# A change to a kernel

A Trainium2 kernel in raw Bass. Each change is traced through the code before it is run; then its result is given, and at the end why.

## The inputs

From the reference program:

~~~python
D_MODEL = 1024
BATCH = 1
SEQ = 1024
DEPTH = 1
D_ATT = D_MODEL // 2
D_SSM = D_MODEL - D_ATT
HEAD_DIM = 64
ATT_HEADS = D_ATT // HEAD_DIM
ATT_KV_HEADS = 2
GQA = ATT_HEADS // ATT_KV_HEADS
KV_DIM = ATT_KV_HEADS * HEAD_DIM
L_CMP = 32
CMP_STRIDE = 16
L_SLC = 64
TOP_N = 8
WIN = 256
QBLK = 128
FORCE_SCORE = 1.0e4
NEG_INF = -1.0e30
SSM_HEAD_DIM = 64
SSM_HEADS = D_SSM // SSM_HEAD_DIM
SSM_GROUPS = 2
HEADS_PER_GROUP = SSM_HEADS // SSM_GROUPS
D_STATE = 128
CONV_W = 4
SSD_CHUNK = 128
D_CONV = D_SSM + 2 * SSM_GROUPS * D_STATE
N_EGROUPS = 4
EXPERTS_PER_GROUP = 4
N_EXPERTS = N_EGROUPS * EXPERTS_PER_GROUP
TOP_K_INNER = 2
D_EXPERT = 256
SPLIT_SIZES = (D_ATT, KV_DIM, KV_DIM, KV_DIM, KV_DIM, KV_DIM, KV_DIM, ATT_HEADS * 3, D_SSM, D_CONV, SSM_HEADS)
D_IN = sum(SPLIT_SIZES)
EPS = 1e-6
kernel_name = "nsa_ssd_hymba_hiermoe_trunk"
~~~

The reference program's inputs, by name, type and shape:

~~~text
x: float32 [1, 1024, 1024]
attn_norm_w: float32 [1, 1024]
w_in: float32 [1, 1024, 2848]
q_norm_w: float32 [1, 64]
k_norm_w: float32 [1, 3, 64]
cmp_pe: float32 [1, 2, 32, 64]
cmp_w1: float32 [1, 2, 2048, 64]
cmp_w2: float32 [1, 2, 64, 64]
attn_out_norm_w: float32 [1, 512]
conv_w: float32 [1, 4, 1024]
conv_b: float32 [1, 1024]
dt_bias: float32 [1, 8]
A_log: float32 [1, 8]
D_skip: float32 [1, 8]
ssm_norm_w: float32 [1, 512]
w_out: float32 [1, 1024, 1024]
ffn_norm_w: float32 [1, 1024]
router_g_w: float32 [1, 1024, 4]
router_g_b: float32 [1, 4]
router_e_w: float32 [1, 1024, 16]
router_e_b: float32 [1, 16]
w_gate: float32 [1, 16, 1024, 256]
w_up: float32 [1, 16, 1024, 256]
w_down: float32 [1, 16, 256, 1024]
~~~

## The kernel

This version passes the check below. Parts that the changes do not touch are left out, as marked.

~~~python
from collections import namedtuple
from contextlib import ExitStack
import concourse.bass as bass
from concourse import mybir
F32 = mybir.dt.float32
BF16 = mybir.dt.bfloat16
I32 = mybir.dt.int32
ACT = mybir.ActivationFunctionType
ALU = mybir.AluOpType
AX = mybir.AxisListType
P = 128
D = 1024
S = 1024
NT = S // P
KD = D // P
HD = 64
NH = 8
NG = 2
GQ = NH // NG
BANK = 512
# ... lines 21 to 28 left out
SH = 8
EPS = 1e-6
NEG = -1.0e30
CMP_COLS = 64
# ... lines 33 to 53 left out
Z_HEAD = 4
def shape_constants():
# ... lines 56 to 75 left out
    rows = np.zeros((NG, CMP_COLS, HD + 17), np.float32)
# ... lines 77 to 82 left out
    rows = np.stack([valid & ~forced, np.where(forced, 1.0e4, np.where(valid, 0.0, -1.0))]).astype(np.float32)
# ... lines 84 to 94 left out
class Names:
    def __init__(self, nc, stack):
        self.nc, self.stack = nc, stack
    def sb(self, name, shape, dt=F32):
        return self.stack.enter_context(self.nc.sbuf_tensor(name, shape, dt))
    def ps(self, name, shape, dt=F32):
        return self.stack.enter_context(self.nc.psum_tensor(name, shape, dt))
    def sem(self, name):
        return self.stack.enter_context(self.nc.semaphore(name))
class Order:
    def __init__(self, engine, sem):
        self.engine, self.sem, self.n = engine, sem, 0
    def mark(self, ins):
        self.n += 1
        ins.then_inc(self.sem, 1)
    def wait(self):
        self.engine.wait_ge(self.sem, self.n)
    def done(self, ins):
        self.mark(ins)
        self.wait()
def build(nc, A, C, out, last="merge"):
    stack = ExitStack()
    with stack:
        N = Names(nc, stack)
        M = {}
# ... lines 120 to 125 left out
def setup_memory(nc, N, M, A, C):
# ... lines 127 to 137 left out
    M["head_rows"] = sb("head_rows", [P, 3, SH])
    M["tri"] = sb("tri", [P, P])
    M["gate_dt"] = sb("gate_dt", [P, NT, 32])
    M["big_u"] = sb("big_u", [P, KD * S])
# ... lines 142 to 162 left out
    M["ps"] = N.ps("ps", [P, 8, BANK])
    M["s_w_out"] = [N.sem("w_out_loaded0"), N.sem("w_out_loaded1")]
    M["dt_steps"] = N.sem("dt_steps")
    M["idx_ready"] = N.sem("slot_index")
    M["s_rows"] = [N.sem("slot_rows0"), N.sem("slot_rows1")]
    M["w_out_scaled"] = N.sem("w_out_scaled")
    M["w_out_sums"] = N.sem("w_out_sums")
    M["h_stored"] = N.sem("h_stored")
    M["s_expert"] = [N.sem(f"expert_loaded{r}") for r in range(RING)]
# ... lines 172 to 184 left out
    M["q_rows"] = N.sem("query_rows")
# ... lines 186 to 189 left out
    at = [0]
# ... lines 191 to 194 left out
        M[name] = view if dt == F32 else view.bitcast(dt)
# ... lines 196 to 228 left out
def project(nc, N, M, A, C, out):
    sem = N.sem
    x_in = M["misc"][:, 0:2048].rearrange("p (b n) -> p b n", b=2)
    xn1 = M["misc"][:, 2048:3072]
    uT = M["big_u"][:, :].rearrange("p (k t) -> p k t", k=KD)
# ... lines 234 to 244 left out
    ps, ident, vecT, qkT = M["ps"], M["ident"], M["vecT"], M["qkT"]
# ... lines 246 to 260 left out
    ord_act, ord_dve, ord_pool = sem("scalar_order1"), sem("vector_order1"), sem("pool_order1")
# ... lines 262 to 291 left out
    def w_sums(p):
        _, a12, a21, _ = w_quarters(p)
        rows = sums_odd if p % 2 else sums_even
# ... lines 295 to 302 left out
    with nc.Block() as block:
        @block.sync
        def _(sp):
# ... lines 306 to 309 left out
            def load_w(n):
# ... lines 311 to 320 left out
                for h in range(2):
                    sp.dma_start(wbuf[:, b, 4 * h:4 * h + 4, :],
                                 w_in[:, 4 * h:4 * h + 4, col:col + BANK]).then_inc(s_w[b], 16)
# ... lines 324 to 328 left out
            sp.dma_start(ident[:, :], C["ident"]).then_inc(s_const, 16)
# ... lines 330 to 344 left out
            for i, name in enumerate(("dt_bias", "A_log", "D_skip")):
                sp.dma_start(M["head_rows"][:, i, :], A[name][0].partition_broadcast(P)).then_inc(s_krows, 16)
            sp.dma_start(M["tri"][:, :], C["tri"]).then_inc(s_krows, 16)
            load_x_weights(0)
            load_w(KVB)
            sp.dma_start(M["behind_win"], C["behind_win"]).then_inc(s_tables, 16)
            sp.dma_start(M["behind"], C["behind"]).then_inc(s_tables, 16)
# ... lines 352 to 354 left out
            sp.dma_start(M["stage_mask"], C["mask_later"]).then_inc(s_stage, 16)
# ... lines 356 to 365 left out
            sp.dma_start(M["v_cmp"][:, 0:HD + 17], C["v_cmp_start"]).then_inc(s_small, 16)
            sp.dma_start(M["score_rows"], C["score_rows"].rearrange("p a b c -> p (a b c)")).then_inc(s_small, 16)
            sp.dma_start(M["before"], C["before"].partition_broadcast(P)).then_inc(s_small, 16)
            sp.dma_start(M["behind_cmp"], C["behind_cmp"].rearrange("p c n -> p (c n)")).then_inc(s_tables, 16)
# ... lines 370 to 512 left out
        def _(act):
# ... lines 514 to 552 left out
            def silu(m):
                act.wait_ge(conv_out, m + 1)
                nc.scalar.activation(conv[:, m, 3:3 + S], acc[:, m % 2, :], ACT.Silu).then_inc(conv_silu, 1)
# ... lines 556 to 573 left out
            for c in range(Z_HEAD):
# ... lines 575 to 577 left out
                if c == 1:
                    act.wait_ge(c_read, 2)
                    nc.scalar.activation(hid[:, :, 0:N_CMP], ps[:, 1, 0:NG * N_CMP].rearrange("e (g n) -> e g n", g=NG),
                                         ACT.Silu, bias=M["pe_bias"][:, 0:1]).then_inc(c_hid, 1)
# ... lines 582 to 636 left out
        def _(dve):
# ... lines 638 to 740 left out
            o.mark(nc.vector.tensor_copy(M["masksb"][:, :], M["stage_mask"]))
            o.mark(nc.vector.tensor_copy(M["identb"][:, :], ident[:, :]))
            dve.wait_ge(conv_silu, KD)
            for quarter in range(4):
                last = transpose_queries(nc, M, 0, quarter)
# ... lines 746 to 758 left out
Parts = namedtuple("Parts", "sync gpsimd tensor scalar vector")
AttReady = namedtuple("AttReady", "z_copied z_tiles rows_done")
CMP, WIN, SEL = range(3)
def attend_groups():
    groups = [(CMP, 0), (WIN, 0)]
    for c in range(NT):
        if c + 1 < NT:
            groups += [(CMP, c + 1), (WIN, c + 1)]
        groups += [(SEL, c)]
    return groups
def key_blocks(br, c):
    return {CMP: [0], WIN: list(range(max(0, c - 2), c + 1)), SEL: list(range(c + 1))}[br]
def score_slots(br, c):
    n = len(key_blocks(br, c))
# ... lines 773 to 779 stand in the diff
    keys = {WIN: M["k_win"], SEL: M["k_sel"]}
    vals = {WIN: M["v_win"], SEL: M["v_sel"]}
    behind_cmp = M["behind_cmp"].rearrange("p (c n) -> p c n", c=NT)
    key_hot = M["key_hot"]
    sel_bias = M["sel_bias"].rearrange("p (b q) -> p b q", b=2)
    uT = M["big_u"][:, :].rearrange("p (k t) -> p k t", k=KD)
    w_z = M["big_w"][:, KD * BANK:].rearrange("p (k n) -> p k n", k=KD)
# ... lines 787 to 790 left out
    by_head = lambda v: v.rearrange("p (g r d) -> p g r d", g=NG, r=GQ)
# ... lines 792 to 794 left out
    before = M["before"].rearrange("p (j i) -> p j i", j=N_BLK)
# ... lines 796 to 804 left out
    z_full, z_copied = sem("z_full"), sem("z_copied")
    rows_done = sem("attention_rows_done")
    ord_dve, ord_act = sem("vector_order2"), sem("scalar_order2")
    dt_sem, head_rows, tri, ones = M["dt_steps"], M["head_rows"], M["tri"], M["ones"]
# ... lines 809 to 812 left out
    J = len(slots)
    first_slot, last_slot = {}, {}
    for j, (gi, br, c, pairs) in enumerate(slots):
        first_slot.setdefault((br, c), j)
# ... lines 817 to 820 left out
    def columns(j):
        gi, br, c, pairs = slots[j]
        return CMP_COLS if br == CMP else len(key_blocks(br, c)) * P
    def place(j, i, g):
        n, pairs = columns(j), slots[j][3]
        if n * len(pairs) <= BANK:
            return ps[:, g, i * n:(i + 1) * n]
        if n <= BANK:
            return ps[:, 2 * i + g, 0:n]
        return ps[:, 2 * g:2 * g + 2, :].rearrange("p b n -> p (b n)")[:, 0:n]
    def weights(j, i, g):
        n = columns(j)
        at = (j % 2) * 2048 + (i * NG + g) * n
        return w_rows[:, at:at + n]
    def blocks_of(j):
        gi, br, c, pairs = slots[j]
        if br == CMP:
            return [(None, r, 0) for r in pairs]
        return [(g, r, b) for i, g, r in heads_of(j) for b in range(len(key_blocks(br, c)))]
    def banks_of(j):
# ... lines 841 to 847 stand in the diff
        copies_before.append(copies_before[-1] + len(banks_of(j)))
    sel_at = {first_slot[SEL, c] - 2: c for c in range(NT // 2, NT)}
    sel_count = {c: i + 1 for i, c in enumerate(sorted(sel_at.values()))}
    prep_at = first_slot[SEL, NT // 2]
    bank_users, copy_use, sel_use, prep_use = [], [], {}, None
    for j in range(J + 2):
        if 1 <= j <= J:
            for k in range(len(banks_of(j - 1))):
                copy_use.append(len(bank_users))
                bank_users.append((wT_done, len(copy_use)))
        if j in sel_at:
            sel_use[sel_at[j]] = len(bank_users)
            bank_users.append((sel_rows, sel_count[sel_at[j]]))
        if j == prep_at:
            prep_use = len(bank_users)
# ... lines 863 to 880 stand in the diff
        select_at[last_slot[CMP, c] + 3] = (c, (0,))
        select_at[last_slot[CMP, c] + 4] = (c, (1, 2))
    def sync(sp):
        sp.wait_ge(z_copied, NT - Z_HEAD)
        for k in range(KD // 2, KD):
            sp.dma_start(M["big_w"][:, k * D:(k + 1) * D], A["w_out"][0, k * P:(k + 1) * P, :]).then_inc(M["s_w_out"][1], 16)
    def tensor(pe):
# ... lines 888 to 891 left out
        def scores(j):
            gi, br, c, pairs = slots[j]
            if j == first_slot[br, c]:
                if br == CMP:
                    pe.wait_ge(q_rows, c + 1)
                elif br == SEL and c in sel_count:
# ... lines 898 to 908 stand in the diff
                        for g in range(NG):
                            rows = slice(g * 64, (g + 1) * 64)
                            nc.tensor.matmul(place(j, i, g)[:, at:at + w], sel_bias[rows, c % 2, :], key_hot[rows, at:at + w],
                                             start=True, stop=False)
                    for g in range(NG):
                        rows = slice(g * 64, (g + 1) * 64)
                        k0 = 0 if br == CMP else key_blocks(br, c)[0] * P + at
                        rhs = k_cmp[rows, :] if br == CMP else keys[br][rows, k0:k0 + w]
                        last = nc.tensor.matmul(place(j, i, g)[:, at:at + w], Q[rows, c % 4, r * P:(r + 1) * P], rhs,
                                                start=not chosen, stop=True)
                last.then_inc(scores_full, 1)
        def transposes(j, k):
# ... lines 921 to 924 left out
            for i in range(len(blocks)):
                at = (j % 2) * 2048 + k * BANK + i * P
                last = nc.tensor.transpose(ps[:, bank, i * P:(i + 1) * P], w_rows[:, at:at + P], ident[:, :])
            last.then_inc(wT_full, 1)
        def values(j, a, b):
            gi, br, c, pairs = slots[j]
            if a == 0:
                if j == first_slot[br, c] and gi >= 1:
# ... lines 933 to 935 left out
            w = HD + 17 if br == CMP else HD + 1
            for x in range(a, b):
                g, r, blk = blocks[x]
                if br == CMP:
                    for g in range(NG):
                        rows = slice(g * 64, (g + 1) * 64)
                        last = nc.tensor.matmul(ps[:, 6 + g, r * w:(r + 1) * w], weightsT(j, 0)[rows, x * P:(x + 1) * P],
                                                v_cmp[rows, 0:w], start=True, stop=True)
                    continue
                at = key_blocks(br, c)
                last = nc.tensor.matmul(ps[:, 6 + g, r * w:(r + 1) * w], weightsT(j, x // 4)[:, (x % 4) * P:(x % 4 + 1) * P],
                                        vals[br][:, at[blk], g, :], start=(blk == 0), stop=(blk == len(at) - 1))
# ... lines 948 to 958 left out
        def z_pieces(a, b):
            for i in range(a, b):
                c, k = Z_HEAD + i // KD, i % KD
                if k == 0 and c >= Z_HEAD + 2:
                    pe.wait_ge(z_copied, c - Z_HEAD - 1)
# ... lines 964 to 967 left out
        for j in range(J + 2):
# ... lines 969 to 973 left out
            if n_v and slots[j - 2][1] == CMP:
                values(j - 2, 0, n_v)
                v = n_v
            if j in piece_at:
                z_pieces(piece_at[j][0], piece_at[j][1])
            if j == J + 1:
                next_tensor(pe)
            for k in range(n_t):
# ... lines 982 to 985 left out
                if k == 0 and j in piece_at:
                    z_pieces(piece_at[j][1], piece_at[j][2])
                transposes(j - 1, k)
            if n_t == 0 and j in piece_at:
                z_pieces(piece_at[j][1], piece_at[j][2])
# ... lines 991 to 996 left out
    def scalar(act):
        o = Order(act, ord_act)
        nc.scalar.activation(M["sg"].rearrange("p (c n) -> p c n", c=NT), M["gate_dt"][:, :, 0:NGATE], ACT.Exp,
                             scale=-1.0).then_inc(gates_exp, 1)
        def exponentials(j):
            gi, br, c, pairs = slots[j]
            for x, (i, g, r) in enumerate(heads_of(j)):
                act.wait_ge(max_ready, heads_before[j] + x + 1)
                w, h = weights(j, i, g), g * GQ + r
# ... lines 1006 to 1013 left out
        for j in range(J + 1):
            if j >= 1:
                copy_weights(j - 1)
            if j < J:
                exponentials(j)
            for c in z_copy_at.get(j, ()):
                act.wait_ge(z_full, c - Z_HEAD + 1)
                nc.scalar.activation(z[:, c, :], ps[:, z_bank(c), :], ACT.Copy).then_inc(z_copied, 1)
            if j == last_slot[SEL, 2]:
                act.wait_ge(dt_sem, 2)
# ... lines 1024 to 1033 stand in the diff
            dve.wait_ge(gates_exp, 1)
            o.done(nc.vector.tensor_scalar(M["sg"], M["sg"], 1.0, None, ALU.add))
            o.done(nc.vector.reciprocal(M["sg"], M["sg"]))
        def queries(c, quarter):
            if quarter == 0 and c >= 4:
                dve.wait_ge(scores_full, pairs_before(last_slot[SEL, c - 4] + 1))
            last = transpose_queries(nc, M, c, quarter)
            if quarter == 3:
                last.then_inc(q_rows, 1)
        def pairs_before(j):
            return heads_before[j] // NG
        def scores_with_distance(j):
            gi, br, c, pairs = slots[j]
            n = columns(j)
            if br == CMP:
                table = behind_cmp[:, c, :]
            else:
                table = M["behind_win"][:, WIN_KEYS - n:] if br == WIN else M["behind"][:, S - n:]
            for i, g, r in heads_of(j):
                h = g * GQ + r
                if g == 0:
                    upto = len(pairs) if n * len(pairs) <= BANK else i + 1
# ... lines 1056 to 1059 left out
        def read_values(gi):
            br, c = groups[gi]
            dve.wait_ge(pv_done, last_slot[br, c] + 1)
            w = HD + 17 if br == CMP else HD + 1
            O = ps[:, 6:8, 0:GQ * w].rearrange("p g (r n) -> p g r n", r=GQ)
            dst, tmp = by_head(o_att[:, c, :]), by_head(M["o_tmp"])
            gate_at = {CMP: 0, SEL: 1, WIN: 2}[br]
            d, f = (v[:, br, :].rearrange("p (g r) -> p g r", g=NG) for v in (den, coef))
            if br == CMP:
# ... lines 1069 to 1073 left out
            fb = f.unsqueeze(3).broadcast_to([P, NG, GQ, HD])
            if br == CMP:
                if c >= NT // 2:
                    o.mark(nc.vector.tensor_tensor(imp_h.rearrange("p (g r j) -> p g r j", g=NG, r=GQ), O[:, :, :, HD + 1:w],
                                                   d.unsqueeze(3).broadcast_to([P, NG, GQ, N_BLK]), ALU.mult))
                o.done(nc.vector.tensor_tensor(dst, O[:, :, :, 0:HD], fb, ALU.mult))
                dve.sem_inc(o_read, 1)
            else:
# ... lines 1082 to 1084 left out
                if gi == len(groups) - 1:
                    dve.sem_inc(rows_done, 1)
        def select(c, step):
            all4 = [P, NG, N_BLK, N_BLK]
            sc, im = (v.rearrange("p (g j) -> p g j", g=NG) for v in (score, imp))
            si, sj = sc.unsqueeze(2).broadcast_to(all4), sc.unsqueeze(3).broadcast_to(all4)
            g3, e3 = (v.rearrange("p (g j i) -> p g j i", g=NG, j=N_BLK) for v in (gt, eq))
            row = lambda a: score_rows[:, a, c, :].unsqueeze(1).broadcast_to([P, NG, N_BLK])
            if step == 0:
                o.done(nc.vector.tensor_reduce(im, imp_h.rearrange("p (g r j) -> p g j r", g=NG, r=GQ), AX.X, ALU.add))
                o.done(nc.vector.tensor_tensor(sc, im, row(0), ALU.mult))
                o.done(nc.vector.tensor_tensor(sc, sc, row(1), ALU.add))
                o.mark(nc.vector.tensor_tensor(g3, si, sj, ALU.is_gt))
            elif step == 1:
                o.done(nc.vector.tensor_tensor(e3, si, sj, ALU.is_equal))
                o.done(nc.vector.tensor_tensor(e3, e3, before.unsqueeze(1).broadcast_to(all4), ALU.mult))
            else:
                if sel_count[c] > 1:
                    dve.wait_ge(sel_full, sel_count[c] - 1)
                o.done(nc.vector.tensor_tensor(gt, gt, eq, ALU.add))
                o.done(nc.vector.tensor_reduce(rank, gt.rearrange("p (x i) -> p x i", i=N_BLK), AX.X, ALU.add))
                nc.vector.tensor_scalar(M["sel01"].rearrange("p (g j) -> p g j", g=NG)[:, :, 0:N_BLK],
                                        rank.rearrange("p (g j) -> p g j", g=NG), float(TOP_N) - 0.5, None, ALU.is_lt)\
                    .then_inc(sel_ready, 1)
# ... lines 1109 to 1112 left out
        def ssd_constants():
            prep = Order(dve, prep_steps)
            bank = 4 + prep_use % 2
            dve.wait_ge(prep_full, 1)
            prep.mark(nc.vector.tensor_scalar(flat(2), ps[:, bank, 0:64], -1.0, None, ALU.mult))
            prep.mark(nc.vector.tensor_copy(flat(4), ps[:, bank, 0:64]))
            prep.done(nc.vector.tensor_copy(flat(5), ps[:, bank, 64:128]))
            nc.vector.tensor_tensor(flat(3), flat(5), flat(4), ALU.subtract).then_inc(dt_sem, 1)
            dve.wait_ge(dt_sem, 7)
            nc.vector.tensor_copy(flat(6)[:, 0:1], flat(3)[:, 0:1]).then_inc(dt_sem, 1)
        for j in range(J + 2):
            if j < J:
# ... lines 1125 to 1136 stand in the diff
                if (br, c) == (SEL, 1):
                    o.done(nc.vector.tensor_tensor(part(0), M["gate_dt"][:, :, NGATE:],
                                                   head_rows[:, 0, :].unsqueeze(1).broadcast_to([P, NT, SH]), ALU.add))
                    nc.vector.tensor_scalar(flat(1), flat(0), 0.0, None, ALU.max).then_inc(dt_sem, 1)
# ... lines 1141 to 1143 left out
                if (br, c) == (SEL, 3):
                    dve.wait_ge(dt_sem, 3)
                    nc.vector.tensor_tensor(flat(0), flat(0), flat(1), ALU.add).then_inc(dt_sem, 1)
                    dve.wait_ge(dt_sem, 4)
                    nc.vector.tensor_scalar(flat(6), flat(0), -1.0, None, ALU.mult).then_inc(dt_sem, 1)
# ... lines 1149 to 1154 stand in the diff
                ssd_constants()
    return Parts(sync, None, tensor, scalar, vector), AttReady(z_copied, NT - Z_HEAD, rows_done)
SsdReady = namedtuple("SsdReady", "x_read b_read cb_read dec_read y_read y_ready")
def ssd(nc, N, M, A, C, out):
    sem = N.sem
    ps, ident, identb, conv, z, tri = M["ps"], M["ident"], M["identb"], M["conv"], M["z"], M["tri"]
    u = M["big_u"]
    x_dt = u[:, 0:1024].rearrange("p (b h d) -> p b h d", b=2, h=SH)
    x_decay = u[:, 1024:2048].rearrange("p (b h d) -> p b h d", b=2, h=SH)
    x_skip = u[:, 2048:3072].rearrange("p (b h d) -> p b h d", b=2, h=SH)
    mT = u[:, 3072:5120].rearrange("p (b h l) -> p b h l", b=2, h=SH)
    decT = u[:, 5120:7168].rearrange("p (b h l) -> p b h l", b=2, h=SH)
    b_nat = u[:, 7168:7680].rearrange("p (b g n) -> p b g n", b=2, g=NG)
    state = u[:, 7680:8192].rearrange("p (h d) -> p h d", h=SH)
    y = M["misc"][:, 0:1024].rearrange("p (b h d) -> p b h d", b=2, h=SH)
# ... lines 1170 to 1175 left out
    dt, a, neg_cs, decay, e_cs, e_tot, tmp = (part(i) for i in range(7))
# ... lines 1177 to 1179 left out
    prep_done = sem("ssd_constants_ready")
    dt_sem = M["dt_steps"]
    pre_full = sem("chunk_operands_full")
    x_read, b_read, cb_read, dec_read = sem("x_natural_read"), sem("b_natural_read"), sem("cb_read"), sem("decay_read")
    y_full, y_read = sem("y_full"), sem("y_read")
# ... lines 1185 to 1192 stand in the diff
            sp.dma_start(M["big_w"][:, k * D:(k + 1) * D], A["w_out"][0, k * P:(k + 1) * P, :]).then_inc(M["s_w_out"][0], 16)
    def gpsimd(pool, AT):
        pool.wait_ge(AT.z_copied, AT.z_tiles)
        nc.gpsimd.memset(u[:, 7680:8192], 0.0).then_inc(set_up, 1)
# ... lines 1197 to 1202 left out
    def operands(pe, c):
        tok = slice(3 + c * P, 3 + (c + 1) * P)
        if c >= 1:
            pe.wait_ge(x_read, c)
        for m in range(4):
            nc.tensor.transpose(ps[:, X_BANK, m * P:(m + 1) * P], conv[:, m, tok], ident[:, :])
        if c >= 1:
            pe.wait_ge(b_read, c)
            pe.wait_ge(cb_read, NG * c)
        for g in range(NG):
            nc.tensor.transpose(ps[:, CB_BANK, g * P:(g + 1) * P], conv[:, 4 + g, tok], ident[:, :])
        for g in range(NG):
            nc.tensor.matmul(ps[:, CB_BANK, (2 + g) * P:(3 + g) * P], conv[:, 4 + g, tok], conv[:, 6 + g, tok],
                             start=True, stop=True)
        if c >= 1:
            pe.wait_ge(dec_read, NG * c)
        for g in range(NG):
            o = ps[:, DEC_BANK + g, :]
            nc.tensor.matmul(o, identb[:, :], M["masksb"][:, :].unsqueeze(1).broadcast_to([P, GQ, P]),
                             start=True, stop=True, skip_group_check=True)
            for r in range(GQ):
                last = nc.tensor.matmul(o[:, r * P:(r + 1) * P],
                                        a[:, c, g * GQ + r:g * GQ + r + 1].broadcast_to([P, P]), tri[:, :],
                                        start=False, stop=True, skip_group_check=True)
        last.then_inc(pre_full, 1)
    def tensor(pe, first_tile):
        for c in range(NT):
            tok = slice(3 + c * P, 3 + (c + 1) * P)
            if c + 1 < NT:
                operands(pe, c + 1)
            else:
                first_tile()
            if c >= 1:
                pe.wait_ge(y_read, c)
                pe.wait_ge(st_ready, c)
                for g in range(NG):
                    nc.tensor.matmul(ps[:, YO_BANK, g * GW:(g + 1) * GW], conv[:, 6 + g, tok],
                                     state[:, g * GQ:(g + 1) * GQ, :], start=True, stop=True)
            pe.wait_ge(b_read, c + 1)
            pe.wait_ge(cb_read, NG * (c + 1))
            for h in range(SH):
                last = nc.tensor.matmul(ps[:, YD_BANK, h * HD:(h + 1) * HD], mT[:, c % 2, h, :], x_dt[:, c % 2, h, :],
                                        start=True, stop=True)
            last.then_inc(y_full, 1)
            if c + 1 < NT:
                for g in range(NG):
                    last = nc.tensor.matmul(ps[:, ST_BANK, g * GW:(g + 1) * GW], b_nat[:, c % 2, g, :],
                                            x_decay[:, c % 2, g * GQ:(g + 1) * GQ, :], start=True, stop=True)
                last.then_inc(st_full, 1)
    def scalar(act, AT, first_scales, first_copies, next_copies):
        ss_att, rs_att = M["ss_att"], M["rs_att"]
        ss_ssm, rs_ssm = M["ss_ssm"], sm[:, 480:496]
        o = Order(act, ord_act)
        act.wait_ge(dt_sem, 8)
        for i in (3, 4, 5):
            nc.scalar.activation(flat(i), flat(i), ACT.Exp).then_inc(prep_done, 1)
# ... lines 1259 to 1263 left out
        for c in range(NT):
            act.wait_ge(pre_full, c + 1)
            if c >= 2:
                act.wait_ge(y_full, c - 1)
                act.wait_ge(st_full, c - 1)
            nc.scalar.activation(b_nat[:, c % 2, :, :], ps[:, CB_BANK, 0:2 * P].rearrange("p (g n) -> p g n", g=NG),
                                 ACT.Copy).then_inc(b_read, 1)
            for g in range(NG):
                for r in range(GQ):
                    h = g * GQ + r
                    last = nc.scalar.activation(decT[:, c % 2, h, :], ps[:, DEC_BANK + g, r * P:(r + 1) * P], ACT.Exp,
                                                bias=neg_cs[:, c, h:h + 1])
                last.then_inc(dec_read, 1)
# ... lines 1277 to 1282 stand in the diff
                    o.done(nc.scalar.activation(att_junk, M["o_att"][:, i, :], ACT.Square, accum_out=ss_att[:, i:i + 1]))
            if c == 5:
                o.done(nc.scalar.activation(rs_att, ss_att, ACT.Ln, scale=1.0 / 512, bias=M["eps"][:, 0:1]))
# ... lines 1286 to 1289 left out
        first_copies()
        square(NT - 2)
        next_copies()
# ... lines 1293 to 1320 stand in the diff
            dve.wait_ge(y_full, c + 1)
            dve.wait_ge(x_read, c + 1)
            o.done(nc.vector.tensor_tensor(yb, ps[:, YD_BANK, :].rearrange("p (h d) -> p h d", h=SH), x_skip[:, b],
                                           ALU.add))
            if c >= 1:
                o.done(nc.vector.tensor_tensor(x_skip[:, b], ps[:, YO_BANK, :].rearrange("p (h d) -> p h d", h=SH),
                                               heads(e_cs[:, c, :]), ALU.mult))
            dve.sem_inc(y_read, 1)
            if c + 1 < NT:
                o.done(nc.vector.tensor_tensor(state, state, heads(e_tot[:, c, :]), ALU.mult))
                dve.wait_ge(st_full, c + 1)
                nc.vector.tensor_tensor(state, state, ps[:, ST_BANK, :].rearrange("p (h d) -> p h d", h=SH),
# ... lines 1333 to 1350 stand in the diff
            last = nc.vector.transpose(dst[j * 32:(j + 1) * 32, :, i * 32:(i + 1) * 32],
                                       src[i * 32:(i + 1) * 32, :, j * 32:(j + 1) * 32])
    return last
# ... lines 1354 to 1363 left out
def experts(nc, N, M, A, C, out, places_ready):
    sem = N.sem
    ps = M["ps"]
    w = M["big_w"]
    at = [0]
    def pair(n):
        at[0] += 2 * n
        return w[:, at[0] - 2 * n:at[0]].rearrange("p (b n) -> p b n", b=2)
    xg, xT_, hid, silu, hT_ = pair(D), pair(D), pair(D_EXP), pair(D_EXP), pair(D_EXP)
    acc, y = (M["big_u"][:, i * 2 * D:(i + 1) * 2 * D].rearrange("p (b n) -> p b n", b=2) for i in range(2))
# ... lines 1374 to 1381 left out
    idx_ready, ready = M["idx_ready"], sem("experts_ready")
# ... lines 1383 to 1387 left out
    y_full, y_ready = sem("slot_y_full"), sem("slot_y_ready")
    def over_slots(engine, step):
        for s in range(SLOTS_HEAD):
            if s == 1:
                engine.wait_ge(places_ready, 1)
            step(s, s % 2, s)
        last = engine.value_load(M["last_slot"], min_val=PAIRS // P, max_val=SLOTS - 1)
        with engine.Fori(0, LOOP_PAIRS) as i:
            with engine.If(i * 2 + SLOTS_HEAD < last):
                step(i * 2 + SLOTS_HEAD, 1, SLOTS_HEAD)
                step(i * 2 + SLOTS_HEAD + 1, 0, SLOTS_HEAD)
        return last
    def sync(sp):
        s_w = M["s_expert"]
        sp.sem_inc(y_full, 1)
        def expert_is_there(e):
            sp.wait_ge(s_w[e % RING], 48 * (e // RING + 1))
            sp.sem_inc(ready, 1)
# ... lines 1406 to 1409 left out
        for e in range(3, N_EXP):
            if e >= RING:
                end = sp.value_load(M["expert_end"][0:1, e - RING:e - RING + 1], min_val=0, max_val=SLOTS)
            if e >= RING:
                expert_is_there(e - 2)
                sp.wait_ge(y_full, end + 1)
# ... lines 1416 to 1419 left out
    def gpsimd(pool):
# ... lines 1421 to 1449 left out
        def step(s, b, first):
# ... lines 1451 to 1473 left out
    def tensor(pe):
# ... lines 1475 to 1490 left out
        def gate_up(s, b, first, turn, at):
            pe.wait_ge(ready, turn)
# ... lines 1493 to 1505 left out
        def down(s, b, at, read=None):
# ... lines 1507 to 1514 left out
            last.then_inc(y_full, 1)
        def step(s, b, first):
# ... lines 1517 to 1529 left out
    def scalar(act):
        nc.scalar.preload_act_table(ACT.Silu)
        def activate(s, b, first):
# ... lines 1533 to 1535 left out
            nc.scalar.activation(silu[:, b, :], ps[:, 2 + b, 0:D_EXP], ACT.Silu).then_inc(silu_ready, 1)
        def evacuate_h(s, b, first):
            act.wait_ge(ht_full, s + 1)
            if first >= 2:
                act.wait_ge(y_full, s)
            nc.scalar.activation(hT_[:, b, :], ps[:, b, 0:D_EXP], ACT.Copy).then_inc(ht_ready, 1)
        def step(s, b, first):
# ... lines 1543 to 1552 left out
    def vector(dve):
# ... lines 1554 to 1564 left out
        def add_sums(s, b, first):
            dve.wait_ge(s_acc[b], (s + (2 - b)) * 8)
            dve.wait_ge(y_full, s + 2)
# ... lines 1568 to 1571 left out
        def step(s, b, first):
# ... lines 1573 to 1582 left out
def merge(nc, N, M, A, C, out):
    sem = N.sem
    ps, ident = M["ps"], M["ident"]
# ... lines 1586 to 1593 left out
    at = [5120]
# ... lines 1595 to 1604 left out
    before = before_.rearrange("p (j i) -> p j i", j=N_BLK)
# ... lines 1606 to 1613 left out
    both, both_sum = cols_bf16(P), cols_bf16(N_EXP)
# ... lines 1615 to 1619 left out
    assert at[0] <= 7680
# ... lines 1621 to 1631 left out
    def cat_sums(p):
        _, a12, a21, _ = quarters(p)
        rows = [o_att[:, 2 * p + i, :].rearrange("p (k t) -> p k t", k=4) for i in range(2)]
        return rows[0], rows[1], a21, a12
# ... lines 1636 to 1663 left out
    hT_full, hT_evac = [sem("hT_full0"), sem("hT_full1")], [sem("hT_ready0"), sem("hT_ready1")]
    act_plan = sem("scalar_plan_steps")
    counts_in, counts_out = sem("pair_counts_in"), sem("pair_counts_full")
    tok_in, tok_out, tok_copied = sem("token_operands"), sem("token_table_full"), sem("token_table_ready")
# ... lines 1668 to 1675 stand in the diff
        @block.sync
        def _(sp):
            def load_x(c):
# ... lines 1679 to 1681 left out
            AT.sync(sp)
            sp.wait_ge(AR.rows_done, 1)
            SS.sync(sp)
# ... lines 1685 to 1687 left out
            sp.wait_ge(R.cb_read, NG * NT)
# ... lines 1689 to 1692 left out
            sp.dma_start(edges, C["slot_edges"]).then_inc(s_route, 16)
            sp.dma_start(iota, C["iota"]).then_inc(s_route, 16)
            sp.dma_start(token, C["token_up"]).then_inc(s_route, 16)
            sp.dma_start(tri_strict, C["tri_strict"]).then_inc(s_route, 16)
            sp.dma_start(before_, C["before"].partition_broadcast(P)).then_inc(s_route, 16)
            sp.wait_ge(R.y_ready, NT)
# ... lines 1699 to 1716 left out
        def _(pool):
            SS.gpsimd(pool, AR)
            o = Order(pool, summed)
            for p in range(1, PAIRS_T):
# ... lines 1721 to 1725 left out
                o.mark(nc.gpsimd.tensor_tensor(s2, s1, a11, ALU.subtract))
# ... lines 1727 to 1738 left out
        def _(pe):
            def first_cat_transposes():
                pe.wait_ge(cat_ready, 3)
                pe.wait_ge(R.x_read, NT)
                pe.wait_ge(R.b_read, NT)
                pe.wait_ge(R.cb_read, NG * NT)
# ... lines 1745 to 1825 left out
            def first_tile():
                first_cat_transposes()
                pe.wait_ge(M["w_out_scaled"], KD)
                pe.wait_ge(R.dec_read, NG * NT)
# ... lines 1830 to 1833 left out
            def first_products(p):
# ... lines 1835 to 1840 left out
                h_transposes(f, 1)
                h_transposes(f, 0)
                product(p, 1, 0, 2)
                route(f)
                product(p, 1, 2, 4)
            AT.tensor(pe)
            SS.tensor(pe, first_tile)
            first_pair(0, 1, 0, KD)
            pe.wait_ge(att_transposed, 1)
            pe.wait_ge(cat_transposed, 1)
            attention_transposes(2)
            pe.wait_ge(R.y_read, NT)
            h_transposes(0, 0)
            first_pair(1, 0, 0, KD)
# ... lines 1855 to 1958 left out
        def _(dve):
# ... lines 1960 to 2000 left out
            def choose(a, b):
# ... lines 2002 to 2034 left out
                o.wait()
# ... lines 2036 to 2201 left out
def kernel(**inputs):
# ... lines 2203 to 2206 left out
    arrays, A, C = {}, {}, {}
    for name, a in inputs.items():
        a = np.ascontiguousarray(a)
        arrays[f"in_{name}"] = a
        A[name] = nc.dram_tensor(f"in_{name}", a.shape, mybir.dt.from_np(a.dtype), kind="ExternalInput").ap()
    for name, a in shape_constants().items():
        a = np.ascontiguousarray(a)
        arrays[f"const_{name}"] = a
        C[name] = nc.dram_tensor(f"const_{name}", a.shape, mybir.dt.from_np(a.dtype), kind="ExternalInput").ap()
# ... lines 2216 to 2218 left out
~~~

## The check

Each version is built for the chip and then run in the instruction-level simulator with its race detector on. The run must end, and the outputs must be finite and agree with the reference within bounds. A version can fail by a data race, a semaphore race, a deadlock, NaN or inf, wrong values, a read of memory that it has not written, or a refusal by the build. The simulator fills memory that was never written with NaN and refuses most reads of bytes that still belong to an earlier tile. The race detector takes semaphore waits and drains, with what follows from them, as order. Queue order serves between TensorE's matmuls and transposes, except in the row-tile case below; on another engine it does not order a compute instruction's write after an earlier compute instruction's read, whatever the distance. It also counts as data races, when nothing orders them, two engines on one PSUM bank and 32-partition quadrant, reads included; two matmuls from different row tiles of one tiling mode into one bank and quadrant; and two Pool instructions in which different Q7 cores both read or both write the same 16 partitions, the cores being counted from each operand's start partition. A wait on an engine's compute instruction covers its earlier compute instructions. Most reads of SBUF or PSUM bytes last written under another tensor's name are refused, padding included.

## Change 1, to the kernel above

~~~diff
--- before.py
+++ after.py
@@ -773,7 +773,7 @@
     if n == 1:
         return [[0, 1, 2, 3]]
     return [[0, 1], [2, 3]] if n <= 4 else [[0], [1], [2], [3]]
-def attend(nc, N, M, A, C, out, next_tensor):
+def attend(nc, N, M, A, C, out, next_tensor, next_vector):
     sem = N.sem
     ps, ident, identb, Q, qn = M["ps"], M["ident"], M["identb"], M["Q"], M["qn"]
     k_cmp, v_cmp = M["k_cmp"], M["v_cmp"]
@@ -841,7 +841,8 @@
         blocks = blocks_of(j)
         return [blocks[i:i + 4] for i in range(0, len(blocks), 4)]
     def weightsT(j, k):
-        return uT[:, 4 * ((J - 1 - j) % 2) + k, 0:BANK]
+        at = ((4096, 6144, 4608, 6656) if (J - 1 - j) % 2 == 0 else (0, 1024, 2048, 3072))[k]
+        return M["big_u"][:, at:at + BANK]
     heads_before, copies_before = [0], [0]
     for j in range(J):
         heads_before.append(heads_before[-1] + len(heads_of(j)))
@@ -863,18 +864,18 @@
             bank_users.append((dt_sem, 7))
     queries_at = {0: [(1, 0), (1, 1)], 1: [(1, 2), (1, 3)]}
     for c in range(1, NT - 1):
-        j0, n = first_slot[WIN, c], first_slot[CMP, c + 1] - first_slot[WIN, c]
+        j0, n = first_slot[CMP, c], first_slot[CMP, c + 1] - first_slot[CMP, c]
         for quarter in range(4):
             queries_at.setdefault(j0 + quarter * n // 4, []).append((c + 1, quarter))
     first_wide = first_slot[WIN, 2]
     n_pieces = (NT - Z_HEAD) * KD
     piece_at, done = {}, 0
-    for j in range(first_wide):
-        n = n_pieces * (j + 1) // first_wide - done
+    for j in range(first_wide - 1):
+        n = n_pieces * (j + 1) // (first_wide - 1) - done
         piece_at[j], done = (done, done + (n + 1) // 2, done + n), done + n
     z_copy_at = {}
     for c in range(Z_HEAD, NT):
-        z_copy_at.setdefault(next(j for j in range(first_wide) if piece_at[j][2] >= (c - Z_HEAD + 1) * KD), []).append(c)
+        z_copy_at.setdefault(next(j for j in piece_at if piece_at[j][2] >= (c - Z_HEAD + 1) * KD), []).append(c)
     z_bank = lambda c: 2 + c % 2
     select_at = {}
     for c in sel_count:
@@ -898,11 +899,11 @@
                     pe.wait_ge(sel_rows, sel_count[c])
             if j >= 1:
                 pe.wait_ge(max_ready, heads_before[j])
-            if j == first_wide:
-                pe.wait_ge(z_copied, NT - Z_HEAD)
             n = columns(j)
             chosen = br == SEL and c in sel_count
             for i, r in enumerate(pairs):
+                if j == first_wide and i == 1:
+                    pe.wait_ge(z_copied, NT - Z_HEAD)
                 for at in range(0, n, BANK):
                     w = min(BANK, n - at)
                     if chosen:
@@ -1024,10 +1025,6 @@
                 o.mark(nc.scalar.activation(head_rows[:, 1, :], head_rows[:, 1, :], ACT.Exp))
                 o.done(nc.scalar.activation(flat(0), flat(6), ACT.Exp, scale=-1.0))
                 nc.scalar.activation(flat(0), flat(0), ACT.Ln, bias=1.0).then_inc(dt_sem, 1)
-        act.wait_ge(z_copied, NT - Z_HEAD)
-        zs = z[:, Z_HEAD - 1:NT, :]
-        nc.scalar.activation(zs, zs, ACT.Silu)
-        nc.scalar.preload_act_table_set("natural_log_exp_and_others")
     def vector(dve):
         o = Order(dve, ord_dve)
         def gates():
@@ -1125,12 +1122,8 @@
                 scores_with_distance(j)
             if j == 0:
                 gates()
-            if j in select_at:
-                c, steps = select_at[j]
-                for step in steps:
-                    select(c, step)
-            for c, quarter in queries_at.get(j, ()):
-                queries(c, quarter)
+            if j == J + 1:
+                next_vector(dve)
             if j >= 2 and (j == J + 1 or slots[j - 2][0] != slots[j - 1][0]):
                 gi, br, c, pairs = slots[j - 2]
                 read_values(gi)
@@ -1149,6 +1142,12 @@
                     dve.wait_ge(dt_sem, 5)
                     nc.vector.tensor_tensor(part(1), part(6), head_rows[:, 1, :].unsqueeze(1).broadcast_to([P, NT, SH]),
                                             ALU.mult).then_inc(dt_sem, 1)
+            if j in select_at:
+                c, steps = select_at[j]
+                for step in steps:
+                    select(c, step)
+            for c, quarter in queries_at.get(j, ()):
+                queries(c, quarter)
             if j in sel_at:
                 selection_to_rows(sel_at[j])
             if j == prep_at:
@@ -1185,8 +1184,8 @@
     st_full, st_ready = sem("new_states_full"), sem("state_ready")
     y_ready = sem("y_ready")
     ready = SsdReady(x_read, b_read, cb_read, dec_read, y_read, y_ready)
-    ord_dve, ord_act = sem("vector_order3"), sem("scalar_order3")
-    set_up = sem("ssd_set_up")
+    ord_dve, ord_act, in_steps = sem("vector_order3"), sem("scalar_order3"), sem("first_chunk_steps")
+    set_up, z_ready = sem("ssd_set_up"), sem("z_silu_done")
     X_BANK, CB_BANK, DEC_BANK, YD_BANK, YO_BANK, ST_BANK = 0, 1, 2, 4, 5, 6
     def sync(sp):
         for k in range(KD // 2):
@@ -1277,6 +1276,10 @@
             if c >= 2:
                 square(c - 2)
             if c == 0:
+                act.wait_ge(AT.z_copied, AT.z_tiles)
+                zs = z[:, Z_HEAD - 1:NT, :]
+                nc.scalar.activation(zs, zs, ACT.Silu).then_inc(z_ready, 1)
+                nc.scalar.preload_act_table_set("natural_log_exp_and_others")
                 act.wait_ge(AT.rows_done, 1)
             if c < 4:
                 for i in (2 * c, 2 * c + 1):
@@ -1293,28 +1296,31 @@
         square(NT - 1)
         o.done(nc.scalar.activation(rs_ssm[:, 8:16], ss_ssm[:, 8:16], ACT.Ln, scale=1.0 / 256, bias=M["eps"][:, 0:1]))
         o.done(nc.scalar.activation(rs_ssm[:, 8:16], rs_ssm[:, 8:16], ACT.Exp, scale=-0.5))
+    def heads(v):
+        return v.unsqueeze(2).broadcast_to([P, v.shape[1], HD])
+    def chunk_in(dve, o, c):
+        dve.wait_ge(pre_full, c + 1)
+        b = c % 2
+        if c >= 2:
+            dve.wait_ge(y_full, c - 1)
+            dve.wait_ge(st_full, c - 1)
+        xs = ps[:, X_BANK, :].rearrange("p (h d) -> p h d", h=SH)
+        o.mark(nc.vector.tensor_tensor(x_dt[:, b], xs, heads(dt[:, c, :]), ALU.mult))
+        nc.vector.tensor_tensor(x_skip[:, b], xs, heads(M["head_rows"][:, 2, :]), ALU.mult).then_inc(x_read, 1)
+        o.wait()
+        o.done(nc.vector.tensor_tensor(x_decay[:, b], x_dt[:, b], heads(decay[:, c, :]), ALU.mult))
+        dve.wait_ge(b_read, c + 1)
+        for g in range(NG):
+            dve.wait_ge(dec_read, NG * c + g + 1)
+            nc.vector.tensor_tensor(mT[:, b, g * GQ:(g + 1) * GQ, :], decT[:, b, g * GQ:(g + 1) * GQ, :],
+                                    ps[:, CB_BANK, (2 + g) * P:(3 + g) * P].unsqueeze(1).broadcast_to([P, GQ, P]),
+                                    ALU.mult).then_inc(cb_read, 1)
+    def first_vector(dve):
+        dve.wait_ge(prep_done, 3)
+        dve.wait_ge(set_up, 1)
+        chunk_in(dve, Order(dve, in_steps), 0)
     def vector(dve, next_transposes):
         o = Order(dve, ord_dve)
-        rows = M["head_rows"]
-        def heads(v):
-            return v.unsqueeze(2).broadcast_to([P, v.shape[1], HD])
-        def chunk_in(c):
-            dve.wait_ge(pre_full, c + 1)
-            b = c % 2
-            if c >= 2:
-                dve.wait_ge(y_full, c - 1)
-                dve.wait_ge(st_full, c - 1)
-            xs = ps[:, X_BANK, :].rearrange("p (h d) -> p h d", h=SH)
-            o.mark(nc.vector.tensor_tensor(x_dt[:, b], xs, heads(dt[:, c, :]), ALU.mult))
-            nc.vector.tensor_tensor(x_skip[:, b], xs, heads(rows[:, 2, :]), ALU.mult).then_inc(x_read, 1)
-            o.wait()
-            o.done(nc.vector.tensor_tensor(x_decay[:, b], x_dt[:, b], heads(decay[:, c, :]), ALU.mult))
-            dve.wait_ge(b_read, c + 1)
-            for g in range(NG):
-                dve.wait_ge(dec_read, NG * c + g + 1)
-                nc.vector.tensor_tensor(mT[:, b, g * GQ:(g + 1) * GQ, :], decT[:, b, g * GQ:(g + 1) * GQ, :],
-                                        ps[:, CB_BANK, (2 + g) * P:(3 + g) * P].unsqueeze(1).broadcast_to([P, GQ, P]),
-                                        ALU.mult).then_inc(cb_read, 1)
         def chunk_out(c):
             b = c % 2
             yb = y[:, b]
@@ -1333,18 +1339,17 @@
                                         ALU.add).then_inc(st_ready, 1)
             if c >= 1:
                 o.done(nc.vector.tensor_tensor(yb, yb, x_skip[:, b], ALU.add))
+            if c == Z_HEAD - 1:
+                dve.wait_ge(z_ready, 1)
             nc.vector.tensor_tensor(o_ssm[:, c, :].rearrange("p (h d) -> p h d", h=SH), yb,
                                     z[:, c, :].rearrange("p (h d) -> p h d", h=SH), ALU.mult).then_inc(y_ready, 1)
-        dve.wait_ge(prep_done, 3)
-        dve.wait_ge(set_up, 1)
-        chunk_in(0)
         for c in range(NT):
             if c + 1 < NT:
-                chunk_in(c + 1)
+                chunk_in(dve, o, c + 1)
             else:
                 next_transposes()
             chunk_out(c)
-    return Parts(sync, gpsimd, tensor, scalar, vector), ready, lambda pe: operands(pe, 0)
+    return Parts(sync, gpsimd, tensor, scalar, vector), ready, lambda pe: operands(pe, 0), first_vector
 def transpose_chunks(nc, dst, src):
     for i in range(P // 32):
         for j in range(P // 32):
@@ -1668,8 +1673,8 @@
     w_in, w_full = sem("weight_operands"), sem("weight_table_full")
     places_ready = sem("slot_places_ready")
     ord_dve, ord_act = sem("vector_order4"), sem("scalar_order4")
-    SS, R, ssd_first_tensor = ssd(nc, N, M, A, C, out)
-    AT, AR = attend(nc, N, M, A, C, out, ssd_first_tensor)
+    SS, R, ssd_first_tensor, ssd_first_vector = ssd(nc, N, M, A, C, out)
+    AT, AR = attend(nc, N, M, A, C, out, ssd_first_tensor, ssd_first_vector)
     rs_att = M["rs_att"]
     E = experts(nc, N, M, A, C, out, places_ready)
     with nc.Block() as block:
~~~

### Trace

1. The hunks in order.
- `attend` gains `next_vector`.
- `weightsT` gets new column offsets in `big_u`.
- `queries_at` starts at `first_slot[CMP, c]`.
- z pieces end at slot `first_wide - 2`, and `z_copy_at` follows `piece_at`.
- In `scores`, the `z_copied` wait moves to `i == 1`.
- The end of `attend`'s scalar part loses its Silu, `z_copied` wait and table preload.
- In the vector loop, `next_vector` runs at J+1, while `select` and `queries` move behind `read_values`.
- New semaphores are `in_steps` and `z_ready`.
- The SSD scalar part does the Silu at c = 0.
- `heads` and `chunk_in` are hoisted, `first_vector` is created, and `chunk_out` waits on `z_ready` at c = 3.
- `ssd` returns four values, and `merge` unpacks four.

2. Slot numbers. CMP has one key block, so one slot. The order is CMP0 j0, WIN0 j1, CMP1 j2, WIN1 j3 and 4, SEL0 j5, CMP2 j6, WIN2 j7 and 8. So `first_wide` is 7. Slots before it have at most 8 blocks, hence at most two transposed banks, k = 0 and 1.

3. Could the new `weightsT` columns destroy tokens that z still needs? z pieces for chunks 4..7 read tokens 512..1023, columns k*1024+512 onward. Offsets 4608 and 6656 are exactly such columns, for k = 4 and 6. They are entries 2 and 3, used only with 9 or more blocks, so first at slot 7 (12 blocks). The copy of slot 7's bank 2 follows a PE transpose, which PE issues after the `i == 1` wait for `z_copied` 4. Each z copy waits for `z_full`, so the reads of uT are over. Offsets 4096 and 6144 are tokens 0..511, which z pieces do not read. The order holds. The two parity sets do not overlap each other either.

4. z piece arithmetic. With six slots, `done` is 5, 10, 16, 21, 26, 32. Copies land at j = 1 (c4), 2 (c5), 4 (c6), 5 (c7). PE begins c6 at piece 16 in loop 3 and needs `z_copied` 1; ScalarE gave it in its loop 1. c7 begins at piece 24, in loop 4's second half (21..23, then 24 and 25), and needs `z_copied` 2, from loop 2. c6's copy in ScalarE loop 4 needs piece 23, which precedes PE's transposes of slot 3. No cycle arises.

5. Does the later wait expose a bank? For slot 7, n = 384 with two pairs gives 768 > 512, so `place` uses `2 * i + g`: banks 0 and 1 for i = 0, banks 2 and 3 for i = 1. z uses `2 + c % 2`, banks 2 and 3. The wait stands before the first write to them. The i = 0 pair signals `scores_full` earlier, which only releases work on banks 0 and 1. PE's wait needs the c7 copy in ScalarE loop 5, which does not need slot 7.

6. Queries. For c = 1, j0 = 2 and n = 4, so queries(2) run at 2, 3, 4, 5, before CMP2 at 6. Queries(c+1) overwrite Q slot (c+1)%4, last used by chunk c-3. The wait names `last_slot[SEL, c - 3]`; just before CMP c stands SEL c-2, so SEL c-3 is already earlier and the wait can be met. The final quarter lies at j0+3n//4, before `first_slot[CMP, c + 1]`, so `q_rows` arrives in time. For c = 6 the same arithmetic holds.

7. Does putting queries behind `read_values` make a cycle? In VectorE loop j that read waits for values(j-2), issued in PE loop j. The scores waiting on these queries come in a later PE loop. Values of the next group wait on `o_read` from an earlier VectorE loop. It can always proceed.

8. Select. With CMP c at slot j (c >= 4), `imp_h` is written in loop j+2, step 0 runs at j+3, and steps 1 and 2 at j+4. WIN c occupies j+1 and j+2, so its `read_values` is in j+4, now between step 0 and step 1. `gt` therefore lives across a write of `M["o_tmp"]`, `den` and `coef`. The placement of these tensors is in omitted lines, so an overlap can be neither shown nor excluded. `selection_to_rows(7)` is at j+5 (SEL6 has four slots), after j+4; for c = 4 it is j+6. The names `c` and `br` used in the `(SEL, 1)` blocks come from `slots[j - 2]`, and the rebinding of `c` now happens after them.

9. `first_vector` at J+1: can it hang?
- `prep_done` 3 needs `dt_sem` 8, from `ssd_constants` at SEL4, and the end of ScalarE's attention loop at J. The exact ScalarE call sequence is omitted.
- `set_up` needs only `z_copied`.
- `pre_full` 1 comes from `next_tensor` in PE loop J+1, before values(J-1).
- `b_read` 1 and `dec_read` 2 are given by ScalarE before its `act.wait_ge(AT.rows_done, 1)`, and the new `z_copied` wait is long met.
VectorE then reads the last values and gives `rows_done`. No circle.

10. Memory in chunk 0. VectorE writes x_dt 0:512, x_decay 1024:1536, x_skip 2048:2560, mT 3072:4096. Slot J-2 has odd parity and holds its weights in 0:512, 1024:1536, 2048:2560 and 3072:3584. Its values are PE work of loop J, ahead of the operands that raise `pre_full`; TensorE matmuls complete in program order, as the Trainium skill's TensorE page states. Slot J-1 now sits in 4096:5120 and 6144:7168, which are mT and decT for b = 1. Those are written only after `pre_full` 2, issued after values(J-1). ScalarE's decT b = 0 (5120:6144) and b_nat (7168:7424) miss them, as does the state at 7680:8192.

11. PSUM in that span. VectorE reads bank 0, then bank 1 only after `b_read`. ScalarE reads bank 1, then banks 2 and 3. PE works in banks 6 and 7, and operands(1) waits for `x_read`, `b_read`, `cb_read` and `dec_read`. No bank is shared unordered.

12. Counts. `in_steps` goes to 1 at x_dt and 2 at x_decay under its own Order; `ord_dve` starts afresh for chunk 1. `x_read` is still one per chunk and `cb_read` two. PE's reading of mT, x_dt and x_decay waits `cb_read`, whose increments come later on VectorE and cover them.

13. Silu of z. The range is chunks 3..7. Chunks 4..7 are ScalarE copies covered by the `z_copied` wait; chunk 3 comes from the previous block. Readers are `chunk_out` for c >= 3, behind `z_ready` 1; chunks 0..2 are outside the Silu's range. ScalarE reaches it before `rows_done`, so VectorE is not blocked for ever. The preload restores the exp/ln set after the Silu. The removed `rows` name has no remaining use in the printed `vector`; `heads`, `dt` and `decay` belong to `ssd`'s scope.

14. Weighing. No printed line yields a fault. The riskiest new access is VectorE's early write of chunk 0 over slot J-2's weights, closed by `dve.wait_ge(pre_full, c + 1)` together with the exchanged parity in `weightsT`. The residual doubt is the unseen placement of `gt` against `o_tmp`. The forecast is a pass.

Verdict before the run: it passes the check (chance of passing: 85 in 100).

### Result

The version failed with a data race.

~~~text
PsumBankConflict: PSUM bank conflict (core 0): PE WRITE(ps) and the earlier DVE READ(ps) both use PSUM bank 6, partitions 0-31, and nothing orders them: the earlier instruction is DVE instruction #831 and engine PE is only synchronized with DVE instructions through #828.
Prior Instruction I-6962 : DVE TensorTensor wait:S[vector_order2]>=118 out=[dt.float32@big_w_set+1716:[[8192, 128], [1, 512]]] in=[dt.float32@ps_set+3072:[[4096, 128], [512, 2], [65, 4], [1, 64]], dt.float32@big_w_set+3732:[[8192, 128], [1, 8], [0, 64]]] op=AluOpType.mult  update:S[values_read]++1
Current Instruction I-3874 :  PE Matmult out=[dt.float32@ps_set+3072:[[4096, 128], [1, 256]]] in=[dt.float32@big_u_set+1024:[[8192, 128], [1, 256]], dt.float32@big_u_set+7168:[[8192, 128], [1, 128]]] start_tensor_calc=True stop_tensor_calc=True tile_size=(128, 128) tile_position=(0, 0) 
~~~

## Trying a fix

Offset 3072 is 6 * 512, bank 6. The DVE line, with [65, 4] and `values_read`, is the last SEL group's product in `read_values`. The PE line reads `x_decay` at 1024 and `b_nat` at 7168: chunk 0's first `ST_BANK` matmul. Before the change, `chunk_in(0)` followed that read, so `cb_read` covered it. Now `next_vector(dve)` precedes `read_values`, and PE's waits in chunk 0 reach only `chunk_in`, consistent with #828 against #831. Step 11 left out this matmul. PE needs a wait on something signalled after the read: `rows_done`, which already guards `o_att` for ScalarE. Putting it just before the `ST_BANK` matmuls leaves `operands(1)` and bank 4 free. It also covers bank 7 for every later PE write.

~~~diff
--- before.py
+++ after.py
@@ -1225,5 +1225,5 @@
                                         start=False, stop=True, skip_group_check=True)
         last.then_inc(pre_full, 1)
-    def tensor(pe, first_tile):
+    def tensor(pe, AT, first_tile):
         for c in range(NT):
             tok = slice(3 + c * P, 3 + (c + 1) * P)
@@ -1245,4 +1245,6 @@
             last.then_inc(y_full, 1)
             if c + 1 < NT:
+                if c == 0:
+                    pe.wait_ge(AT.rows_done, 1)
                 for g in range(NG):
                     last = nc.tensor.matmul(ps[:, ST_BANK, g * GW:(g + 1) * GW], b_nat[:, c % 2, g, :],
@@ -1850,5 +1852,5 @@
                 product(p, 1, 2, 4)
             AT.tensor(pe)
-            SS.tensor(pe, first_tile)
+            SS.tensor(pe, AR, first_tile)
             first_pair(0, 1, 0, KD)
             pe.wait_ge(att_transposed, 1)
~~~

`rows_done` rises after the last `read_values`, whose attention values PE has already issued before `SS.tensor`, so the wait orders bank 6 and closes no cycle. It is raised once and never lowered, so no count changes. ScalarE and sync already wait on the same event. What remains is a fault hidden behind this one: the unseen placement of `gt` against `o_tmp`, or a later access in the SSD part that relied on the old order. Chance of passing: 85 in 100.

The patched version passed the check.

The pass confirms that `rows_done` orders the last read before bank 6 is reused; the patched version was not run on a chip. It cures the fault and keeps the change. Chunk 0's state matmuls reuse bank 6, so they have to wait for that read in any case. `rows_done` may also make them wait for the sum into `o_att`, which likely stands in left-out lines 1082 to 1084. A wait on `values_read`, which the message shows the read raising, would be nearer. The wait that puts the completed read before `rows_done` is not printed either; the race detector's pass is the evidence for it.

## Why change 1 failed

The deciding rule comes from the check and the Trainium skill's PSUM page alike: two engines that use one bank and quadrant need an order between them. By the check, a wait on an engine's compute instruction covers that instruction and its earlier compute instructions; it does not cover a later read. Before the change, chunk 0's `chunk_in` stood after all of VectorE's attention work, so `pe.wait_ge(cb_read, NG * (c + 1))` protected the read by position. A chip is exposed too: the page gives `PSUM_COLLISION` and wrong data for overlapping accesses, and a matmul landing first would destroy unread attention values.

The trace in hindsight. Step 11 went wrong: "PE works in banks 6 and 7, and operands(1) waits for `x_read`, `b_read`, `cb_read` and `dec_read`. No bank is shared unordered." It listed the waits without asking whether their increments still came after the last `read_values`, and stopped before the chunk 0 products. The printed list of bank numbers that ends in `ST_BANK`, the slice `ps[:, 6:8, 0:GQ * w]` and the new place of `next_vector` were enough to show the clash. What step 12 says of `cb_read` holds for `mT`, `x_dt` and `x_decay`, but it does not reach the attention read. Step 14 is false where it says "No printed line yields a fault" and forecasts a pass. It named a `big_u` write as the riskiest access, though that one had its wait and bank 6 had lost its own. The doubt about `gt` and `o_tmp` did not show in the patched version's run. The slot, parity and column counts of steps 2, 3, 8 and 10 stand on recount.

To carry over. When work that raises a semaphore is moved ahead of a read on the same engine, list every wait on that semaphore and ask whether it used to cover the read by position. If it did, follow the waiting engine to its first write of the same bytes, or in PSUM its first access to the same bank and quadrant, and see that some other wait orders it.
